# A change to a kernel

A Trainium2 kernel in Tile for eight cores. Each change is traced through the code before it is run; then its result is given, and at the end why.

## The inputs

From the reference program:

~~~python
D_MODEL = 1024
BATCH = 1
SEQ = 128
DEPTH = 1
DEC_BATCH = 1
DEC_SEQ = 1024
PAST_LEN = 128
GRID_W = 64
N_DIR = 2
N_DN_HEADS = 8
DN_HEAD_DIM = 128
D_DN = N_DN_HEADS * DN_HEAD_DIM
D_RG = 1024
N_RG_BLOCKS = 8
RG_BLOCK = D_RG // N_RG_BLOCKS
D_MIX = D_DN + D_RG
CONV_W = 4
CONV_PAD_L = 2
CONV_PAD_R = CONV_W - 1 - CONV_PAD_L
CHUNK = 64
RG_C = 8.0
EPS = 1e-6
OFF_Z = 3 * D_DN
OFF_B = 4 * D_DN
OFF_A = OFF_B + N_DIR * N_DN_HEADS
OFF_RX = OFF_A + N_DIR * N_DN_HEADS
OFF_RG = OFF_RX + D_RG
D_IN = OFF_RG + D_RG
kernel_name = 'hybrid_deltanet_rglru_diffusion_step'
_drawn_inputs = setup_float32
def setup_float32(seed: int = 0) -> dict:
    key = jax.random.key(0)
    ks = jax.random.split(key, 23)
    f32 = jnp.float32
    nrm = lambda k, shape, s: s * jax.random.normal(k, shape, f32)
    L = DEPTH
    dt = jnp.exp(jax.random.uniform(ks[14], (L, N_DIR, N_DN_HEADS), f32, math.log(1e-3), math.log(1e-1)))
    u = jax.random.uniform(ks[22], (L, N_DIR, D_RG), f32, 0.9, 0.999)
    log_sig = jnp.log(u) / RG_C
    return {
        'x_prompt': nrm(ks[0], (BATCH, SEQ, D_MODEL), 1.0),
        'x_sample': nrm(ks[1], (DEC_BATCH, DEC_SEQ, D_MODEL), 1.0),
        'state_delta': nrm(ks[2], (DEC_BATCH, L, N_DIR, N_DN_HEADS, DN_HEAD_DIM, DN_HEAD_DIM), 0.3),
        'state_rglru': nrm(ks[3], (DEC_BATCH, L, N_DIR, D_RG), 0.5),
        'c': nrm(ks[4], (DEC_BATCH, D_MODEL), 1.0),
        'c_ctx': nrm(ks[5], (D_MODEL,), 1.0),
        'ada_w': nrm(ks[6], (L, D_MODEL, 3 * D_MODEL), D_MODEL ** -0.5),
        'ada_b': nrm(ks[7], (L, 3 * D_MODEL), 0.02),
        'pre_norm_w': 1.0 + nrm(ks[8], (L, D_MODEL), 0.02),
        'post_norm_w': 1.0 + nrm(ks[9], (L, D_MODEL), 0.02),
        'w_in': nrm(ks[10], (L, D_MODEL, D_IN), D_MODEL ** -0.5),
        'w_out': nrm(ks[11], (L, D_MIX, D_MODEL), D_MIX ** -0.5),
        'dn_conv_w': nrm(ks[12], (L, CONV_W, 3 * D_DN), CONV_W ** -0.5),
        'dn_a_log': jnp.log(jax.random.uniform(ks[13], (L, N_DIR, N_DN_HEADS), f32, 1.0, 16.0)),
        'dn_dt_bias': dt + jnp.log(-jnp.expm1(-dt)),
        'dn_norm_w': 1.0 + nrm(ks[15], (L, DN_HEAD_DIM), 0.02),
        'rg_conv_w': nrm(ks[16], (L, CONV_W, D_RG), CONV_W ** -0.5),
        'rg_conv_b': nrm(ks[17], (L, D_RG), 0.01),
        'rg_w_r': nrm(ks[18], (L, N_DIR, N_RG_BLOCKS, RG_BLOCK, RG_BLOCK), RG_BLOCK ** -0.5),
        'rg_b_r': nrm(ks[19], (L, N_DIR, D_RG), 0.01),
        'rg_w_i': nrm(ks[20], (L, N_DIR, N_RG_BLOCKS, RG_BLOCK, RG_BLOCK), RG_BLOCK ** -0.5),
        'rg_b_i': nrm(ks[21], (L, N_DIR, D_RG), 0.01),
        'rg_lam': log_sig - jnp.log(-jnp.expm1(log_sig)),
    }
def setup_float32(seed=0):
    import zlib
    import numpy as np
    out = dict(_drawn_inputs(seed))
    spreads = {}
    factors = {'state_delta': 4.599,
     'state_rglru': 5.957,
     'post_norm_w': 15.892,
     'dn_norm_w': 27.297,
     'rg_conv_b': 3.656,
     'rg_b_r': 44.057,
     'rg_b_i': 8.0}
    for name, (base, spread) in spreads.items():
        noise = np.random.default_rng([zlib.crc32(name.encode()), seed]).standard_normal(out[name].shape)
        drawn = base * np.exp(spread * noise) if base else spread * noise
        out[name] = __import__('jax').numpy.asarray(drawn.astype(out[name].dtype))
    for name, factor in factors.items():
        out[name] = (out[name] * factor).astype(out[name].dtype)
    return out
def setup_inputs():
    return {k: jnp.asarray(v).astype(jnp.bfloat16) for k, v in setup_float32(0).items()}
~~~

## The kernel

This version passes the check below. Parts that the changes do not touch are left out, as marked.

~~~python
import math
import ml_dtypes
import numpy as np
import concourse.bass as bass
from concourse import mybir
from concourse.libnrt import PhysicalAddress
from concourse.replica_groups import get_dma_mask_from_physical, logical_to_physical_core_id
BF = mybir.dt.bfloat16
F32 = mybir.dt.float32
AF = mybir.ActivationFunctionType
ALU = mybir.AluOpType
C8 = ("core_a", "core_b", "hbm")
GROUPS = [list(range(8))]
EPS = 1e-6
LEVELS = (2, 4, 8, 16, 32, 64)
def input_shard_spec():
    return {
        "x_sample": (None, C8, None),
        "state_delta": (None, None, None, C8, None, None),
        "state_rglru": (None, None, None, C8),
        "ada_w": (None, None, C8),
        "ada_b": (None, C8),
# ... lines 23 to 61 left out
def _pos():
    quarter = 256
    freqs = np.exp(-math.log(10000.0) * np.arange(quarter, dtype=np.float32) / quarter)
    ar = np.arange(16, dtype=np.float32)[:, None] * freqs[None]
    ac = np.arange(64, dtype=np.float32)[:, None] * freqs[None]
    row = np.concatenate([np.sin(ar), np.cos(ar)], 1)
    col = np.concatenate([np.sin(ac), np.cos(ac)], 1)
    rows = np.repeat(row, 64, 0).reshape(8, 128, 512).transpose(1, 0, 2)
    cols = np.concatenate([col, col], 0)
    return (np.ascontiguousarray(rows).astype(ml_dtypes.bfloat16), cols.astype(ml_dtypes.bfloat16))
def kernel(tc, ins, outs):
    nc = tc.nc
    V, S, G, T = nc.vector, nc.scalar, nc.gpsimd, nc.tensor
    pid = nc.partition_id()
    cnp, coff = _consts()
    rows_np, cols_np = _pos()
    c_dram = nc.inline_tensor(cnp, name="kconst")
    pr_dram = nc.inline_tensor(rows_np, name="kposr")
    pc_dram = nc.inline_tensor(cols_np, name="kposc")
    NCC = cnp.shape[1]
# ... lines 82 to 87 left out
    def alloc(name, shape, dt, at=None):
        size = int(np.prod(shape[1:])) * mybir.dt.size(dt)
        size = (size + 31) // 32 * 32
        if at is None:
            at = pos[0]
            pos[0] += size
        return sb.tile(shape, dt, name=name, offset=at)
    def ps(dt=F32, n=512):
        return pm.tile([128, n], dt, name="m", tag="m")
    def ts(dt=F32, n=512):
        return po.tile([128, n], dt, name="o", tag="o")
    e1 = pos[0]
    XG = [alloc("xg%d" % h, [128, 8, 576], BF) for h in range(2)]
    ADA = alloc("ada", [128, 8, 384], BF)
    PER = alloc("per", [128, 512], BF)
    PEC = alloc("pec", [128, 512], BF)
    XS = [alloc("xs%d" % h, [128, 4, 144], BF) for h in range(2)]
    pos[0] = e1 + 32768
    WO = alloc("wo", [128, 16, 1024], BF, at=e1)
    e2 = pos[0]
    HT = alloc("ht", [128, 8, 1152], BF)
    WBA = alloc("wba", [128, 8, 32], BF)
    WA = [alloc("w%d" % g, [128, 8, 128], BF) for g in range(4)]
    pos[0] += 512
    WZ = alloc("wz", [128, 2, 8, 128], BF)
    W = [WA[g][:] for g in range(4)] + [WZ[:, g] for g in range(2)]
    e3 = pos[0]
    RAW = [alloc("raw%d" % r, [128, 1158], BF) for r in range(4)]
    SQ = [alloc("sq%d" % d, [128, 1152], BF) for d in range(2)]
    TI = [alloc("ti%d" % d, [128, 1152], BF, at=(e3 + 4 * 2336, e3)[d]) for d in (0, 1)]
    BX = [alloc("bx%d" % d, [128, 1152], BF, at=e3 + 2336 * (1 + d)) for d in (0, 1)]
    ID = alloc("id", [128, 128], BF)
    CN = alloc("cn", [128, NCC], BF)
    C = {n: CN[:, o:o + w] for n, (o, w) in coff.items()}
    C["ident"] = ID[:]
    CF = alloc("cf", [128, 5, 128], F32)
    KQ = alloc("kq", [128, 2, 1152], BF)
    eV = pos[0]
    VT = alloc("vt", [128, 1152], BF)
    RECV1 = alloc("recv1", [128, 8, 128], BF, at=eV)
    ZS = alloc("zs", [128, 1152], BF)
    GS = alloc("gs", [128, 1152], BF)
    XF = alloc("xf", [128, 1152], BF)
    PA = alloc("pa", [32, 128], BF)
    PB = alloc("pb", [32, 128], BF)
    PC = alloc("pc", [4, 3, 128], BF)
    AB = alloc("ab", [1, 4], BF)
    X = alloc("x", [128, 1024], BF)
    e7 = pos[0]
    XP = alloc("xp", [16, 1024], BF)
    XPF = alloc("xpf", [128, 1024], BF, at=e7)
    WRI = alloc("wri", [128, 2, 2, 128], BF)
    ST = alloc("st", [128, 2, 9, 128], BF)
    r8 = "(k p) -> k p"
    Y_ = nc.sync
    poolord = tc.manual_schedule(engines={mybir.EngineType.Pool, mybir.EngineType.Activation, mybir.EngineType.PE,
                                          mybir.EngineType.SP})
    poolord.__enter__()
    S.dma_start(out=PEC[:], in_=pc_dram[:, :])
    Y_.dma_start(out=X[:], in_=ins["x_sample"][0])
    S.dma_start(out=ID[:], in_=c_dram[:, 0:128])
    Y_.dma_start(out=PER[:], in_=pr_dram[:, bass.ds(pid, 1), :].rearrange("p o c -> p (o c)"))
    G.dma_start(out=PA[0:8, :], in_=ins["c_ctx"][:].rearrange(r8, p=128))
    S.dma_start(out=PA[8:16, :], in_=ins["c"][0].rearrange(r8, p=128))
    Y_.dma_start(out=XP[:], in_=ins["x_prompt"][0, bass.ds(pid * 16, 16), :])
    G.dma_start(out=PA[16:19, :], in_=ins["ada_b"][0].rearrange(r8, p=128))
    G.dma_start(out=PA[19:27, :], in_=ins["pre_norm_w"][0].rearrange(r8, p=128))
    Y_.dma_start(out=ADA[:], in_=ins["ada_w"][0].rearrange("(k p) c -> p k c", p=128))
    win = ins["w_in"][0]
    def wload(g):
        base = (1024, 0, 2048, 4128, 3072, 5152)[g]
        Y_.dma_start(out=W[g],
                     in_=win[:, base:base + 1024][:, bass.ds(pid * 128, 128)].rearrange("(k p) c -> p k c", p=128))
    def loads1():
        Y_.dma_start(out=PC[:], in_=ins["dn_conv_w"][0].rearrange("t (g c) -> t g c", g=3)[:, :, bass.ds(pid * 128, 128)])
        Y_.dma_start(out=AB[:, 0:2], in_=ins["dn_a_log"][0].rearrange("d o -> o d"))
        Y_.dma_start(out=AB[:, 2:4], in_=ins["dn_dt_bias"][0].rearrange("d o -> o d"))
        Y_.dma_start(out=PB[0:4, :], in_=ins["rg_conv_w"][0])
        Y_.dma_start(out=PB[4:5, :], in_=ins["rg_conv_b"][:, :])
        Y_.dma_start(out=PB[5:7, :], in_=ins["rg_b_r"][0])
        Y_.dma_start(out=PB[7:9, :], in_=ins["rg_b_i"][0])
        Y_.dma_start(out=PB[9:11, :], in_=ins["rg_lam"][0])
        Y_.dma_start(out=PB[11:13, :], in_=ins["state_rglru"][0, 0])
        Y_.dma_start(out=PB[13:14, :], in_=ins["dn_norm_w"][:, :])
        Y_.dma_start(out=PB[14:22, :], in_=ins["post_norm_w"][0].rearrange(r8, p=128))
    loads1()
    Y_.dma_start(out=CN[:], in_=c_dram[:, :])
    Y_.dma_start(out=WBA[:], in_=win[:, 4096:4128].rearrange("(k p) c -> p k c", p=128))
    def loads2():
        for g in (0, 1, 3, 2, 4, 5):
            wload(g)
        Y_.dma_start(out=WRI[:, 0], in_=ins["rg_w_r"][0, :, 0].rearrange("d k j -> k d j"))
        Y_.dma_start(out=WRI[:, 1], in_=ins["rg_w_i"][0, :, 0].rearrange("d k j -> k d j"))
        Y_.dma_start(out=ST[:, 0, 0, :], in_=ins["state_delta"][0, 0, 0, 0])
        Y_.dma_start(out=ST[:, 1, 7, :], in_=ins["state_delta"][0, 0, 1, 0])
        Y_.dma_start(out=XPF[:], in_=ins["x_prompt"][0])
        for q in range(4):
            kk = (8, 12, 0, 4)[q]
            Y_.dma_start(out=WO[:, kk:kk + 4, :],
                         in_=ins["w_out"][0, kk * 128:(kk + 4) * 128, :].rearrange("(k p) c -> p k c", p=128))
    NH = alloc("nh", [128, 12], F32)
    PH = alloc("ph", [128, 12], F32)
    V.memset(NH[:], -0.5)
    V.memset(PH[:], 0.5)
    BCON = alloc("bcon", [128, 2], F32)
    V.memset(BCON[:], 128.0 * EPS * EPS)
    PAc = alloc("pac", [128, 32], F32)
    SC = alloc("sc", [128, 2, 8], BF)
    MY = alloc("my", [128, 6], F32)
    MOD = alloc("mod", [128, 8, 6], F32)
    SS = alloc("ss", [128, 2], F32)
    RSTD = alloc("rstd", [128, 2], F32)
    JUNK = alloc("junk", [128, 1024], BF)
    DG = alloc("dg", [128, 144], BF)
    GRP = ((0, 4), (4, 8), (8, 9))
    e4 = pos[0]
    PBUF = {}
    for g, (a, b_) in enumerate(GRP):
        for b in LEVELS:
            PBUF[g, b] = alloc("pl%d_%d" % (g, b), [128, 2, b_ - a, 128], BF)
    UW = alloc("uw", [128, 9, 2, 2, 128], BF, at=e4)
    AQ = alloc("aq", [128, 8, 4, 128], BF, at=e4 + 9216)
    V.memset(SS[:], 1.0)
    S.activation(RSTD[:, 0:1], SS[:, 0:1], AF.Silu)
    for lo, hi in ((0, 2), (1026, 1029), (1157, 1158)):
        for r in range(4):
            G.memset(RAW[r][:, lo:hi], 0.0)
    V.tensor_tensor(X[:, 0:512], X[:, 0:512], PER[:], ALU.add)
    V.tensor_tensor(X[:, 512:1024], X[:, 512:1024], PEC[:], ALU.add)
    S.activation(JUNK[:], X[:], AF.Square, accum_out=SS[:, 0:1])
    S.activation(JUNK[0:16, :], XP[:], AF.Square, accum_out=SS[0:16, 1:2])
    for c, m in ((0, 128), (1, 16)):
        G.tensor_scalar(RSTD[0:m, c:c + 1], SS[0:m, c:c + 1], 1.0 / 1024, EPS, ALU.mult, ALU.add)
        G.tensor_tensor(RSTD[0:m, c:c + 1], RSTD[0:m, c:c + 1], NH[0:m, 0:1], ALU.pow)
    tpa = ps(BF, 1024)
    T.transpose(tpa[:, 0:27], PA[0:27, :], C["ident"][0:27, 0:27])
    S.activation(SC[:].rearrange("p a b -> p (a b)"), tpa[:, 0:16], AF.Silu)
    V.tensor_scalar(DG[:, 0:128], C["ident"], RSTD[:, 0:1], None, ALU.mult)
    V.tensor_scalar(DG[0:16, 128:144], C["ident"][0:16, 0:16], RSTD[0:16, 1:2], None, ALU.mult)
    ccx = tc.collective(replica_groups=GROUPS, shared_outs=[XG[0][:], XG[1][:], MOD[:]], sems=3)
    cc = ccx.__enter__()
    xincs = []
    def xsend(h):
        for kk in (0, 2):
            p = ps()
            for k in (kk, kk + 1):
                f = slice((h * 4 + k) * 128, (h * 4 + k + 1) * 128)
                o = (k - kk) * 144
                T.matmul(p[:, o:o + 128], X[:, f], DG[:, 0:128], start=True, stop=True)
            for k in (kk, kk + 1):
                f = slice((h * 4 + k) * 128, (h * 4 + k + 1) * 128)
                o = (k - kk) * 144
                T.matmul(p[:, o + 128:o + 144], XP[:, f], DG[0:16, 128:144], start=True, stop=True)
            dst = XS[h][:, kk:kk + 2, :].rearrange("p k c -> p (k c)")
            if kk == 0:
                V.tensor_copy(dst, p[:, 0:288])
            else:
                S.copy(dst, p[:, 0:288])
        xincs.append(cc.remote_dma_broadcast_einops(XG[h][:], XS[h][:].rearrange("p k c -> p (k c)"),
                                                    remote_sem=cc.sems[h], repeat="R p f -> S p R f"))
    V.tensor_copy(PAc[:, 0:11], tpa[:, 16:27])
    xsend(0)
    pmod = ps()
    for jb in range(3):
        for k in range(8):
            T.matmul(pmod[:, jb * 2:jb * 2 + 2], ADA[:, k, jb * 128:(jb + 1) * 128], SC[:, :, k],
                     start=(k == 0), stop=(k == 7))
    V.tensor_tensor(MY[:].rearrange("p (a b) -> p a b", a=3), pmod[:, 0:6].rearrange("p (a b) -> p a b", a=3),
                    PAc[:, 0:3].unsqueeze(2).broadcast_to([128, 3, 2]), ALU.add)
    minc = cc.remote_dma_broadcast_einops(MOD[:], MY[:], remote_sem=cc.sems[2], repeat="R p f -> S p R f")
    xsend(1)
    V.tensor_copy(WA[0][:, 0, 0:1], XS[1][:, 0, 0:1])
    loads2()
    for j, n in enumerate(("LE", "GT", "GE", "LT", "ones")):
        G.tensor_copy(CF[:, j, :], C[n])
    for b in LEVELS[0:2]:
        G.memset(PBUF[0, b][:], 0.0)
    cc.wait_inc(cc.sems[2], minc, acquire=[MOD[:]])
    for h in range(2):
        cc.wait_inc(cc.sems[h], xincs[h], acquire=[XG[h][:]])
    ccx.__exit__(None, None, None)
    MODv = MOD[:].rearrange("p s (j a) -> p (s j) a", a=2)
    SCL = alloc("scl", [128, 8, 2], F32)
    V.scalar_tensor_tensor(SCL[:], MODv[:, 8:16, :], 1.0, PAc[:, 3:11].unsqueeze(2).broadcast_to([128, 8, 2]),
                           ALU.add, ALU.mult)
    for k in range(8):
        src = XG[k // 4]
        c0 = (k % 4) * 144
        o = HT[:, k, 0:1024].rearrange("p (r c) -> p r c", r=8)
        if k % 4 == 3:
            S.activation(o, src[:, :, c0:c0 + 128], AF.Identity, scale=SCL[:, k, 1:2], bias=MODv[:, k, 1:2])
        else:
            V.tensor_scalar(o, src[:, :, c0:c0 + 128], SCL[:, k, 1:2], MODv[:, k, 1:2], ALU.mult, ALU.add)
        V.tensor_scalar(HT[:, k, 1024:1152].rearrange("p (r c) -> p r c", r=8), src[:, :, c0 + 128:c0 + 144],
                        SCL[:, k, 0:1], MODv[:, k, 0:1], ALU.mult, ALU.add)
    tpc = ps(BF, 1024)
    for g in range(3):
        T.transpose(tpc[:, g * 4:g * 4 + 4], PC[0:4, g, :], C["ident"][0:4, 0:4])
    CW = alloc("cw", [128, 16], F32)
    V.tensor_copy(CW[:, 0:12], tpc[:, 0:12])
    tab = ps()
    T.matmul(tab[:, 0:4], C["ones"][0:1, :], AB[0:1, :], start=True, stop=True)
    ABC = alloc("abc", [128, 4], F32)
    V.tensor_copy(ABC[:], tab[:, 0:4])
    tpb = ps(BF, 1024)
    T.transpose(tpb[:, 0:22], PB[0:22, :], C["ident"][0:22, 0:22])
    PBc = alloc("pbc", [128, 24], F32)
    V.tensor_copy(PBc[:, 0:22], tpb[:, 0:22])
    V.tensor_copy(CW[:, 12:16], PBc[:, 0:4])
    CWG = (1, 0, 2, 3)
    eC = pos[0]
    CD = alloc("cd", [128, 4, 4, 128], BF)
    RECV2 = alloc("recv2", [128, 8, 128], BF, at=eC)
    for r in range(4):
        for t in range(4):
            (V if r < 2 else G).tensor_scalar(CD[:, r, t, :], C["ident"], CW[:, CWG[r] * 4 + t:CWG[r] * 4 + t + 1],
                                              None, ALU.mult)
    for b in LEVELS:
        for g in range(3):
            if g or b > 4:
                G.memset(PBUF[g, b][:], 0.0)
    CH = ((0, 512), (512, 512), (1024, 128))
    def roff(t0):
        return t0 + 2 if t0 < 1024 else t0 + 5
    def proj(g, evac, ch=CH):
        for t0, n in ch:
            p = ps()
            for k in range(8):
                T.matmul(p[:, 0:n], W[g][:, k, :], HT[:, k, t0:t0 + n], start=(k == 0), stop=(k == 7))
            evac(p, t0, n)
    def raw_evac(r):
        def f(p, t0, n):
            o = RAW[r][:, roff(t0):roff(t0) + n]
            if r == 0 or (t0 // 512) % 2 == 0:
                V.tensor_copy(o, p[:, 0:n])
            else:
                S.copy(o, p[:, 0:n])
        return f
    def conv(r, evac, later=None):
        for t0, n in CH:
            p = ps()
            for t in range(4):
                o = roff(t0) - 2 + t
                T.matmul(p[:, 0:n], CD[:, r, t, :], RAW[r][:, o:o + n], start=(t == 0), stop=(t == 3))
            if later is None:
                evac(p, t0, n)
            else:
                later.append((p, t0, n))
    def ba():
        p = ps()
        T.matmul(p[:, 0:288], C["zeros"], CN[:, 0:288], start=True, stop=False, skip_group_check=True)
        for i in range(9):
            for k in range(8):
                T.matmul(p[:, i * 32:(i + 1) * 32], HT[:, k, i * 128:(i + 1) * 128], WBA[:, k, :],
                         start=False, stop=(k == 7), skip_group_check=True)
        return p
    pba = ba()
    BA = alloc("ba", [128, 9, 4], F32)
    V.tensor_copy(BA[:], pba[:, 0:288].rearrange("p (i g h) -> p i g h", g=4, h=8)[:, :, :, bass.ds(pid, 1)]
                  .rearrange("p i g o -> p i (g o)"))
    BE = alloc("be", [128, 9, 2], F32)
    GG = alloc("gg", [128, 9, 2], F32)
    t1 = alloc("t1", [128, 9, 2], F32)
    t2 = alloc("t2", [128, 9, 2], F32)
    NEA = alloc("nea", [128, 2], F32)
    S.activation(BE[:], BA[:, :, 0:2], AF.Exp, scale=-1.0)
    V.tensor_scalar(BE[:], BE[:], 1.0, None, ALU.add)
    V.reciprocal(BE[:], BE[:])
    V.tensor_tensor(t1[:], BA[:, :, 2:4], ABC[:, 2:4].unsqueeze(1).broadcast_to([128, 9, 2]), ALU.add)
    V.scalar_tensor_tensor(t2[:], t1[:], -1.0, t1[:], ALU.mult, ALU.min)
    S.activation(t2[:], t2[:], AF.Exp)
    S.activation(NEA[:], ABC[:, 0:2], AF.Exp)
    SPL = alloc("spl", [128, 4], F32)
    V.scalar_tensor_tensor(SPL[:, 0:2], PBc[:, 9:11], -1.0, PBc[:, 9:11], ALU.mult, ALU.min)
    S.activation(SPL[:, 0:2], SPL[:, 0:2], AF.Exp)
    S.activation(t2[:], t2[:], AF.Ln, bias=1.0)
    S.activation(SPL[:, 0:2], SPL[:, 0:2], AF.Ln, bias=1.0)
    V.scalar_tensor_tensor(t1[:], t1[:], 0.0, t2[:], ALU.max, ALU.add)
    V.scalar_tensor_tensor(GG[:], t1[:], -1.0, NEA[:].unsqueeze(1).broadcast_to([128, 9, 2]), ALU.mult, ALU.mult)
    HC = alloc("hc", [128, 4], F32)
    V.tensor_scalar(SPL[:, 2:4], PBc[:, 9:11], -1.0, 0.0, ALU.mult, ALU.max)
    V.tensor_tensor(SPL[:, 0:2], SPL[:, 0:2], SPL[:, 2:4], ALU.add)
    V.tensor_scalar(HC[:, 0:2], SPL[:, 0:2], -4.0, None, ALU.mult)
    V.tensor_scalar(HC[:, 2:4], SPL[:, 0:2], 2.0, None, ALU.mult)
    proj(0, raw_evac(0))
    proj(1, raw_evac(1), CH[0:1])
    def silu_sq(p, t0, n):
        S.activation(KQ[:, 0, t0:t0 + n], p[:, 0:n], AF.Silu)
        S.activation(SQ[0][:, t0:t0 + n], KQ[:, 0, t0:t0 + n], AF.Square)
    conv(0, silu_sq)
    KT = alloc("kt", [128, 9, 128], BF)
    eT = pos[0]
    TOK = alloc("tok", [128, 9, 3, 128], BF)
    RECVP = alloc("recvp", [128, 8, 256], BF, at=eT)
    KD = alloc("kd", [128, 9, 2, 128], BF)
    proj(3, raw_evac(3), CH[0:1])
    def ktrans(a, b_):
        n = b_ - a
        p = ps(BF, 1024)
        for i in range(n):
            T.transpose(p[:, i * 128:(i + 1) * 128], KQ[:, 0, (a + i) * 128:(a + i + 1) * 128], C["ident"])
        V.tensor_copy(KT[:, a:b_, :].rearrange("p i c -> p (i c)"), p[:, 0:n * 128])
    def vtrans(a, b_):
        n = b_ - a
        pv = ps(BF, 1024)
        for i in range(n):
            T.transpose(pv[:, i * 128:(i + 1) * 128], VT[:, (a + i) * 128:(a + i + 1) * 128], C["ident"])
        V.tensor_tensor(TOK[:, a:b_, 1, :], pv[:, 0:n * 128].rearrange("p (i c) -> p i c", c=128),
                        IK[:, a:b_].unsqueeze(2).broadcast_to([128, n, 128]), ALU.mult)
    pg = ts()
    for j, (m, d) in enumerate(((0, 0), (1, 0), (4, 0), (2, 1), (3, 1), (4, 1))):
        T.matmul(pg[:, j * 9:(j + 1) * 9], CF[:, m, :], GG[:, :, d], start=True, stop=True)
    EX = alloc("ex", [128, 6, 9], F32)
    S.activation(EX[:].rearrange("p a b -> p (a b)"), pg[:, 0:54], AF.Exp)
    e5 = pos[0]
    RG_ = alloc("rmat", [128, 2, 9, 128], BF)
    TR = [alloc("tr%d" % d, [128, 1152], F32, at=(e5, e2 + 18432)[d]) for d in (0, 1)]
    AA = [alloc("aa%d" % d, [128, 1152], F32, at=(e2 + 23040, e4 + 21504)[d]) for d in (0, 1)]
# ... lines 406 to 408 left out
    D = alloc("d", [128, 9, 4, 128], BF)
    NA = alloc("na", [128, 2, 2, 9, 128], BF)
    def decay(i):
        p = ts()
        for d, (m, ng) in enumerate((("GT", "NEGF"), ("LT", "NEGB"))):
            o = d * 256
            T.matmul(p[:, o:o + 128], C["ident"], C[ng], start=True, stop=False)
            T.matmul(p[:, o:o + 128], C[m], RG_[:, d, i, :], start=False, stop=True)
            T.matmul(p[:, o + 128:o + 256], C["ones"], RG_[:, d, i, :], start=True, stop=True)
        S.activation(D[:, i].rearrange("p a c -> p (a c)"), p[:], AF.Exp)
    SK = alloc("sk", [128, 9], F32)
    RK2 = alloc("rk2", [128, 9], F32)
    IK = alloc("ik", [128, 9], F32)
    GAM = alloc("gam", [128, 2, 9], F32)
    KDS = alloc("kds", [128, 2, 9], F32)
    NEG = alloc("neg", [128, 2, 9], F32)
    def gram_k(a, b_):
        pk = ps()
        for i in range(a, b_):
            sl = slice(i * 128, (i + 1) * 128)
            T.matmul(pk[:, (i - a) * 128:(i - a + 1) * 128], KQ[:, 0, sl], KQ[:, 0, sl], start=True, stop=True)
        for i in range(a, b_):
            for d in (0, 1):
                V.scalar_tensor_tensor(NA[:, d, 0, i, :], pk[:, (i - a) * 128:(i - a + 1) * 128], GAM[:, d, i:i + 1],
                                       D[:, i, 2 * d, :], ALU.mult, ALU.mult)
    def gram_q(a, b_):
        n = b_ - a
        for d in (0, 1):
            G.tensor_tensor(D[:, a:b_, 2 * d, :], D[:, a:b_, 2 * d, :],
                            GAM[:, d, a:b_].unsqueeze(2).broadcast_to([128, n, 128]), ALU.mult)
        pk = ps()
        for i in range(a, b_):
            sl = slice(i * 128, (i + 1) * 128)
            T.matmul(pk[:, (i - a) * 128:(i - a + 1) * 128], KQ[:, 0, sl], KQ[:, 1, sl], start=True, stop=True)
        for d in (0, 1):
            V.tensor_tensor(NA[:, d, 1, a:b_, :], pk[:, 0:n * 128].rearrange("p (i c) -> p i c", c=128),
                            D[:, a:b_, 2 * d, :], ALU.mult)
    e6 = pos[0]
    XX = alloc("xx", [128, 2, 9, 128], BF)
    YY = alloc("yy", [128, 2, 9, 128], BF)
    def half(tile, a, n, b, own, w=9):
        ap = tile[:]
        off = a * 128 + (0 if own else b)
        ds_ = w * 128 + (b if own else -b)
        return bass.AP(ap.tensor, ap.offset + off, [ap.ap[0], [ds_, 2], [2 * b, n * 64 // b], [1, b]])
    def half1(tile, d, i, b, own):
        e = d if own else 1 - d
        return tile[:, d, i, :].rearrange("p (q two b) -> p q two b", two=2, b=b)[:, :, e, :]
    def tri_init(g):
        a, b_ = GRP[g]
# ... lines 459 to 469 left out
    def tri_p(g, b):
        a, b_ = GRP[g]
        n = b_ - a
        PL = PBUF[g, b]
        pp = ts()
        for d in (0, 1):
            for i in range(n):
                o = (d * n + i) * 64
                T.matmul(pp[:, o:o + 64].rearrange("p (q b) -> p q b", b=b), NA[:, d, 0, a + i, :],
                         half1(XX, d, a + i, b, True), start=True, stop=True)
        m = C["ML%d" % b].rearrange("p (d c) -> p d c", d=2).unsqueeze(2).broadcast_to([128, 2, n, 64])
        for d in (0, 1):
            V.tensor_tensor(PL[:, d, :, :].rearrange("p n (q two b) -> p n q two b", two=2, b=b)[:, :, :, d, :],
                            pp[:, d * n * 64:(d + 1) * n * 64].rearrange("p (n q b) -> p n q b", n=n, b=b),
                            C["ML%d" % b][:, d * 64:(d + 1) * 64].rearrange("p (q b) -> p q b", b=b)
                            .unsqueeze(1).broadcast_to([128, n, 64 // b, b]), ALU.mult)
    def tri_u(g, b):
        a, b_ = GRP[g]
        n = b_ - a
        PL = PBUF[g, b]
        flat = lambda t: t[:, 0:2 * n * 64].rearrange("p (d q b) -> p d q b", d=2, b=b)
        py = ts()
        T.matmul(flat(py), C["ident"], half(YY, a, n, b, False), start=True, stop=False, skip_group_check=True)
        for d in (0, 1):
            for i in range(n):
                o = (d * n + i) * 64
                T.matmul(py[:, o:o + 64].rearrange("p (q b) -> p q b", b=b), PL[:, d, i, :],
                         half1(YY, d, a + i, b, False), start=False, stop=True, skip_group_check=True)
        if b < 64:
            px = ts()
            for d in (0, 1):
                for i in range(n):
                    o = (d * n + i) * 64
                    T.matmul(px[:, o:o + 64].rearrange("p (q b) -> p q b", b=b), YY[:, d, a + i, :],
                             half1(PL, d, i, b, True), start=True, stop=True)
            xo = half(XX, a, n, b, True)
            V.tensor_tensor(xo, flat(px), xo, ALU.add)
        S.copy(half(YY, a, n, b, False), flat(py))
# ... lines 508 to 514 left out
    V.tensor_tensor(GAM[:], BE[:].rearrange("p i d -> p d i"), RK2[:].unsqueeze(1).broadcast_to([128, 2, 9]), ALU.mult)
    G.tensor_tensor(IK[:], SK[:], PH[:, 0:9], ALU.pow)
    gram_k(0, 4)
    for i in range(4, 8):
        decay(i)
    gram_k(4, 8)
    decay(8)
    proj(1, raw_evac(1), CH[1:2])
    gram_k(8, 9)
    tri_init(0)
    proj(1, raw_evac(1), CH[2:3])
    ktrans(0, 8)
    tri_init(1)
# ... lines 528 to 532 left out
    for d in (0, 1):
        G.tensor_tensor(KD[:, :, d, :], KT[:], KDS[:, d, :].unsqueeze(2).broadcast_to([128, 9, 128]), ALU.mult)
        G.tensor_tensor(TOK[:, 0:8, 2 * d, :], KT[:, 0:8, :], NEG[:, d, 0:8].unsqueeze(2).broadcast_to([128, 8, 128]), ALU.mult)
    for b in LEVELS:
        for g in range(3):
            tri_p(g, b)
        for g in range(3):
            tri_u(g, b)
    proj(3, raw_evac(3), CH[1:3])
    conv(3, lambda p, t0, n: S.activation(XF[:, t0:t0 + n], p[:, 0:n], AF.Identity, bias=PBc[:, 4:5]))
    HB = alloc("hb", [128, 4], F32)
    V.tensor_scalar(HB[:], PBc[:, 5:9], 0.5, None, ALU.mult)
    for d in (0, 1):
        for t0, n in CH:
            for w, dst in ((0, TR), (1, TI)):
                p = ps()
                T.matmul(p[:, 0:n], WRI[:, w, d, :], XF[:, t0:t0 + n], start=True, stop=True)
                S.activation(dst[d][:, t0:t0 + n], p[:, 0:n], AF.Tanh, scale=0.5, bias=HB[:, 2 * w + d:2 * w + d + 1])
    conv(1, lambda p, t0, n: S.activation(KQ[:, 1, t0:t0 + n], p[:, 0:n], AF.Silu))
    proj(2, raw_evac(2))
    conv(2, lambda p, t0, n: S.activation(VT[:, t0:t0 + n], p[:, 0:n], AF.Silu))
    for a, b_ in GRP:
        vtrans(a, b_)
    for a, b_ in GRP:
        gram_q(a, b_)
    for a, b_ in GRP[0:2]:
        for d in (0, 1):
            e = D[:, a:b_, 2 * d + 1, :]
            G.tensor_tensor(e, e, KQ[:, 1, a * 128:b_ * 128].rearrange("p (i c) -> p i c", c=128), ALU.mult)
    S.activation(SQ[1][:], KQ[:, 1, :], AF.Square, scale=math.sqrt(128.0 * 128.0 * EPS))
    pqs = ps()
    for i in range(9):
        T.matmul(pqs[:, i:i + 1], SQ[1][:, i * 128:(i + 1) * 128], C["ones"][:, 0:1], start=True, stop=True)
    QS = alloc("qs", [128, 9], F32)
    V.tensor_scalar(QS[:], pqs[:, 0:9], 1.0 / 128, 128.0 * EPS * EPS, ALU.mult, ALU.add)
    def post(i, act=False):
        p = ts()
        for d in (0, 1):
            if i < 8:
                T.matmul(p[:, d * 256:(d + 1) * 256], YY[:, d, i, :],
                         TOK[:, i, d:d + 2, :].rearrange("p a c -> p (a c)"), start=True, stop=True)
            else:
                o = d * 256 + (128 if d == 0 else 0)
                T.matmul(p[:, o:o + 128], YY[:, d, i, :], TOK[:, i, 1, :], start=True, stop=True)
        if i < 8:
            V.tensor_copy(UW[:, i].rearrange("p d a c -> p (d a c)"), p[:])
        else:
            for d in (0, 1):
                o = d * 256 + (128 if d == 0 else 0)
                V.tensor_copy(UW[:, i, d, 1 - d, :], p[:, o:o + 128])
            return
        pa = ts()
        T.matmul(pa[:, 256:512].rearrange("p (d c) -> p d c", d=2), C["ident"], D[:, i, 1::2, :], start=True, stop=False,
                 skip_group_check=True)
        for d in (0, 1):
            w = UW[:, i, d, d, :]
            T.matmul(pa[:, d * 128:(d + 1) * 128], w, KD[:, i, d, :], start=False, stop=True, skip_group_check=True)
            T.matmul(pa[:, 256 + d * 128:384 + d * 128], w, NA[:, d, 1, i, :], start=False, stop=True, skip_group_check=True)
        (S.copy if act else V.tensor_copy)(AQ[:, i].rearrange("p a c -> p (a c)"), pa[:])
    rgacts = []
    for d in (0, 1):
        rgacts.append(lambda d=d: S.activation(AA[d][:], TR[d][:], AF.Exp, scale=HC[:, d:d + 1], bias=HC[:, d:d + 1]))
        rgacts.append(lambda d=d: S.activation(TR[d][:], TR[d][:], AF.Tanh, scale=HC[:, 2 + d:3 + d],
                                               bias=HC[:, 2 + d:3 + d]))
    for d in (0, 1):
        rgacts.append(lambda d=d: S.activation(BX[d][:], TR[d][:], AF.Sqrt, scale=0.25))
    actord = tc.manual_schedule(engines={mybir.EngineType.Activation})
    actord.__enter__()
    for d in (0, 1):
        G.tensor_scalar(TI[d][:], TI[d][:], 1.0, None, ALU.add)
        G.tensor_tensor(TI[d][:], TI[d][:], XF[:], ALU.mult)
    for f in rgacts:
        f()
    post(8)
    SDO = alloc("sdo", [128, 2, 128], BF)
    psd = ps()
    for d in (0, 1):
        T.matmul(psd[:, d * 128:(d + 1) * 128], KD[:, 8, d, :], UW[:, 8, d, 1 - d, :], start=True, stop=True)
    V.tensor_copy(SDO[:].rearrange("p d c -> p (d c)"), psd[:, 0:256])
    for n, i in enumerate((0, 7, 1, 6, 2, 5, 3, 4)):
        post(i, n >= 2)
    for j in range(7):
        for d in (0, 1):
            i = j if d == 0 else 7 - j
            nx = i + 1 if d == 0 else i - 1
            p = ts()
            T.matmul(p[:, 0:128], KD[:, i, d, :], UW[:, i, d, 1 - d, :], start=True, stop=False)
            T.matmul(p[:, 0:128], AQ[:, i, d, :], ST[:, d, i, :], start=False, stop=True)
            V.scalar_tensor_tensor(ST[:, d, nx, :], ST[:, d, i, :], EX[:, 3 * d + 2, i:i + 1], p[:, 0:128],
                                   ALU.mult, ALU.add)
    proj(4, lambda p, t0, n: S.activation(ZS[:, t0:t0 + n], p[:, 0:n], AF.Silu))
    proj(5, lambda p, t0, n: S.activation(GS[:, t0:t0 + n], p[:, 0:n], AF.Silu))
    S.activation(SS[:, 0:1], SS[:, 1:2], AF.Sqrt)
    RGS = alloc("rgs", [128, 2], BF)
    HH = BX
    for d in (0, 1):
        V.tensor_tensor(TI[d][:], BX[d][:], TI[d][:], ALU.mult)
        V.scalar_tensor_tensor(BX[d][:], AA[d][:], 1.0, TI[d][:], ALU.add, ALU.mult)
        h0 = PBc[:, 11 + d:12 + d]
        if d == 0:
            V.tensor_tensor_scan(HH[d][:, 0:1024], AA[d][:, 0:1024], BX[d][:, 0:1024], h0, ALU.mult, ALU.add)
            V.tensor_tensor_scan(HH[d][:, 1024:1152], AA[d][:, 1024:1152], BX[d][:, 1024:1152], 0.0, ALU.mult, ALU.add)
            V.tensor_copy(RGS[:, 0:1], HH[0][:, 1151:1152])
        else:
            V.tensor_tensor_scan(HH[d][:, 1023::-1], AA[d][:, 1023::-1], BX[d][:, 1023::-1], h0, ALU.mult, ALU.add)
            V.tensor_tensor_scan(HH[d][:, 1151:1023:-1], AA[d][:, 1151:1023:-1], BX[d][:, 1151:1023:-1], 0.0, ALU.mult, ALU.add)
            V.tensor_copy(RGS[:, 1:2], HH[1][:, 1024:1025])
    SEND1 = alloc("send1", [128, 8, 128], BF)
    SENDP = alloc("sendp", [128, 2, 128], BF)
    SEND2 = alloc("send2", [128, 8, 128], BF)
    V.tensor_tensor(HH[0][:], HH[0][:], HH[1][:], ALU.add)
    V.tensor_tensor(SEND1[:, :, 0:128], HH[0][:, 0:1024].rearrange("p (r c) -> p r c", c=128),
                    GS[:, 0:1024].rearrange("p (r c) -> p r c", c=128), ALU.mult)
    V.tensor_tensor(SENDP[:, 1, :], HH[0][:, 1024:1152], GS[:, 1024:1152], ALU.mult)
    def dn_out(a, b_):
        n = (b_ - a) * 128
        SO = alloc("so%d" % a, [128, n], BF, at=e6 + 256 * a)
        OT = alloc("ot%d" % a, [128, n], BF, at=e6 + 2304 + 256 * a)
        p = ts()
        for i in range(a, b_):
            o = p[:, (i - a) * 128:(i - a + 1) * 128]
            for d in (0, 1):
                T.matmul(o, UW[:, i, d, 1 - d, :], NA[:, d, 1, i, :], start=(i == a and d == 0), stop=False, skip_group_check=True)
        if a < 8:
            for i in range(a, b_):
                o = p[:, (i - a) * 128:(i - a + 1) * 128]
                for d in (0, 1):
                    T.matmul(o, ST[:, d, i, :], AQ[:, i, 2 + d, :], start=False, stop=False, skip_group_check=True)
        tok = slice(a * 128, b_ * 128)
        S.activation(SO[:, 0:n], p[:, 0:n], AF.Square)
        m = b_ - a
        p2 = ps()
        for i in range(m):
            T.matmul(p2[:, i:i + 1], SO[:, i * 128:(i + 1) * 128], C["ones"][:, 0:1], start=True, stop=True)
        F = alloc("f%d" % a, [128, 4], F32)
        V.scalar_tensor_tensor(F[:, 0:m], p2[:, 0:m], 1.0 / 128, QS[:, a:b_], ALU.mult, ALU.add)
        S.activation(F[:, 0:m], F[:, 0:m], AF.Sqrt)
        V.reciprocal(F[:, 0:m], F[:, 0:m])
        DF = alloc("df%d" % a, [128, n], BF, at=e6 + 4608 + 256 * a)
        for i in range(m):
            V.tensor_scalar(DF[:, i * 128:(i + 1) * 128], C["ident"], F[:, i:i + 1], None, ALU.mult)
        FA = ps()
        T.matmul(FA[:, 0:n], C["ones"], DF[:], start=True, stop=True)
        V.scalar_tensor_tensor(OT[:, 0:n], p[:, 0:n], PBc[:, 13:14], ZS[:, tok], ALU.mult, ALU.mult)
        if a < 8:
            V.tensor_tensor(SEND2[:, a:b_, :], OT[:, 0:n].rearrange("p (r c) -> p r c", c=128),
                            FA[:, 0:n].rearrange("p (r c) -> p r c", c=128), ALU.mult)
        else:
            V.tensor_tensor(SENDP[:, 0, :], OT[:, 0:n], FA[:, 0:n], ALU.mult)
    dn_out(8, 9)
    dn_out(0, 4)
    dn_out(4, 8)
    prg = ps(BF, 1024)
    T.transpose(prg[0:2, 0:128], RGS[:], C["ident"])
    RGT = alloc("rgt", [2, 128], BF)
    V.tensor_copy(RGT[:], prg[0:2, 0:128])
    actord.__exit__(None, None, None)
    GP = alloc("gp", [128, 8, 2], F32)
    V.tensor_tensor(GP[:], MODv[:, 16:24, :], PBc[:, 14:22].unsqueeze(2).broadcast_to([128, 8, 2]), ALU.mult)
    GR = alloc("gr", [128, 2, 1024], BF)
    GDT = alloc("gdt", [128, 16, 128], BF)
    for w in (1, 0):
        for h in (0, 1):
            p = ps()
            for k in range(4):
                G.tensor_scalar(GDT[:, w * 8 + h * 4 + k, :], C["ident"], GP[:, h * 4 + k, w:w + 1], None, ALU.mult)
                T.matmul(p[:, k * 128:(k + 1) * 128], C["ones"], GDT[:, w * 8 + h * 4 + k, :], start=True, stop=True)
            S.copy(GR[:, w, h * 512:(h + 1) * 512], p[:])
    a2a = "R p S f -> S p R f"
    def exchange(recv, send):
        with tc.collective(replica_groups=GROUPS, shared_outs=[recv[:]], sems=1) as cc:
            (rs,) = cc.sems
            inc = cc.remote_dma_broadcast_einops(recv[:], send[:], remote_sem=rs, rearrange=a2a)
            cc.wait_inc(rs, inc, acquire=[recv[:]])
    GSD = alloc("gsd", [128, 8, 256], BF, at=e4 + 17408)
    GRG = alloc("grg", [2, 8, 128], BF)
    GYP = alloc("gyp", [128, 8, 128], BF, at=e3 + 4 * 2336 + 2304)
    YPB = alloc("ypb", [128, 128], BF)
# ... lines 711 to 743 left out
    SX = alloc("sx", [128, 8], F32)
    def rms_factor(c, halves):
        if halves:
            V.tensor_scalar(SX[:, c + 2:c + 3], SX[:, c:c + 1], SX[:, c + 1:c + 2], EPS, ALU.add, ALU.add)
        else:
            V.tensor_scalar(SX[:, c + 2:c + 3], SX[:, c:c + 1], EPS, None, ALU.add)
        S.activation(SX[:, c + 2:c + 3], SX[:, c + 2:c + 3], AF.Sqrt)
        V.reciprocal(SX[:, c + 2:c + 3], SX[:, c + 2:c + 3])
    FIN = alloc("fin", [128, 1024], BF, at=e5)
# ... lines 753 to 756 left out
    YB = alloc("yb", [128, 512], BF, at=e3 + 8192)
# ... lines 758 to 761 left out
    GFIN = [alloc("gfin%d" % h, [128, 8, 512], BF, at=e2 + 8192 * h) for h in range(2)]
# ... lines 763 to 781 left out
        S.dma_start(out=outs[1][0][:, h * 512:(h + 1) * 512].rearrange("(r p) c -> p r c", r=8), in_=GFIN[h][:])
    FP = alloc("fp", [128, 1024], BF, at=e6 + 6912)
# ... lines 784 to 793 left out
~~~

## The check

Each version is built for the chip and then run in the instruction-level simulator with its race detector on. The run must end, and the outputs must be finite and agree with the reference within bounds. A version can fail by a data race, a semaphore race, a deadlock, NaN or inf, wrong values, a read of memory that it has not written, or a refusal by the build. The simulator fills memory that was never written with NaN and refuses most reads of bytes that still belong to an earlier tile. Tile gives a tile its slot at its first write; tiles of one tag take their slots in the order in which the code first writes them, while other ready work may be reordered; a deadlock over slots is found when the kernel is built.

## Change 1, to the kernel above

~~~diff
--- before.py
+++ after.py
@@ -154,6 +154,7 @@
     G.dma_start(out=PA[19:27, :], in_=ins["pre_norm_w"][0].rearrange(r8, p=128))
     Y_.dma_start(out=ADA[:], in_=ins["ada_w"][0].rearrange("(k p) c -> p k c", p=128))
     win = ins["w_in"][0]
+    Y_.dma_start(out=WBA[:], in_=win[:, 4096:4128].rearrange("(k p) c -> p k c", p=128))
     def wload(g):
         base = (1024, 0, 2048, 4128, 3072, 5152)[g]
         Y_.dma_start(out=W[g],
@@ -170,11 +171,12 @@
         Y_.dma_start(out=PB[11:13, :], in_=ins["state_rglru"][0, 0])
         Y_.dma_start(out=PB[13:14, :], in_=ins["dn_norm_w"][:, :])
         Y_.dma_start(out=PB[14:22, :], in_=ins["post_norm_w"][0].rearrange(r8, p=128))
+    wload(0)
     loads1()
-    Y_.dma_start(out=CN[:], in_=c_dram[:, :])
-    Y_.dma_start(out=WBA[:], in_=win[:, 4096:4128].rearrange("(k p) c -> p k c", p=128))
     def loads2():
-        for g in (0, 1, 3, 2, 4, 5):
+        wload(1)
+        Y_.dma_start(out=CN[:], in_=c_dram[:, :])
+        for g in (3, 2, 4, 5):
             wload(g)
         Y_.dma_start(out=WRI[:, 0], in_=ins["rg_w_r"][0, :, 0].rearrange("d k j -> k d j"))
         Y_.dma_start(out=WRI[:, 1], in_=ins["rg_w_i"][0, :, 0].rearrange("d k j -> k d j"))
@@ -195,7 +197,7 @@
     SC = alloc("sc", [128, 2, 8], BF)
     MY = alloc("my", [128, 6], F32)
     MOD = alloc("mod", [128, 8, 6], F32)
-    SS = alloc("ss", [128, 2], F32)
+    SS = alloc("ss", [128, 4], F32)
     RSTD = alloc("rstd", [128, 2], F32)
     JUNK = alloc("junk", [128, 1024], BF)
     DG = alloc("dg", [128, 144], BF)
@@ -214,10 +216,13 @@
             G.memset(RAW[r][:, lo:hi], 0.0)
     V.tensor_tensor(X[:, 0:512], X[:, 0:512], PER[:], ALU.add)
     V.tensor_tensor(X[:, 512:1024], X[:, 512:1024], PEC[:], ALU.add)
-    S.activation(JUNK[:], X[:], AF.Square, accum_out=SS[:, 0:1])
-    S.activation(JUNK[0:16, :], XP[:], AF.Square, accum_out=SS[0:16, 1:2])
+    S.activation(JUNK[:, 0:512], X[:, 0:512], AF.Square, scale=1.0 / 32, accum_out=SS[:, 0:1])
+    V.scalar_tensor_tensor(JUNK[:, 512:1024], X[:, 512:1024], 1.0 / 1024, X[:, 512:1024], ALU.mult, ALU.mult,
+                           accum_out=SS[:, 2:3])
+    S.activation(JUNK[0:16, 0:512], XP[:, 0:512], AF.Square, scale=1.0 / 32, accum_out=SS[0:16, 1:2])
+    S.activation(JUNK[0:16, 0:512], XP[:, 512:1024], AF.Square, scale=1.0 / 32, accum_out=SS[0:16, 3:4])
     for c, m in ((0, 128), (1, 16)):
-        G.tensor_scalar(RSTD[0:m, c:c + 1], SS[0:m, c:c + 1], 1.0 / 1024, EPS, ALU.mult, ALU.add)
+        V.tensor_scalar(RSTD[0:m, c:c + 1], SS[0:m, c:c + 1], SS[0:m, c + 2:c + 3], EPS, ALU.add, ALU.add)
         G.tensor_tensor(RSTD[0:m, c:c + 1], RSTD[0:m, c:c + 1], NH[0:m, 0:1], ALU.pow)
     tpa = ps(BF, 1024)
     T.transpose(tpa[:, 0:27], PA[0:27, :], C["ident"][0:27, 0:27])
@@ -256,12 +261,26 @@
                     PAc[:, 0:3].unsqueeze(2).broadcast_to([128, 3, 2]), ALU.add)
     minc = cc.remote_dma_broadcast_einops(MOD[:], MY[:], remote_sem=cc.sems[2], repeat="R p f -> S p R f")
     xsend(1)
-    V.tensor_copy(WA[0][:, 0, 0:1], XS[1][:, 0, 0:1])
+    V.tensor_copy(WA[1][:, 0, 0:1], XS[1][:, 0, 0:1])
     loads2()
-    for j, n in enumerate(("LE", "GT", "GE", "LT", "ones")):
-        G.tensor_copy(CF[:, j, :], C[n])
-    for b in LEVELS[0:2]:
-        G.memset(PBUF[0, b][:], 0.0)
+    ONE1 = alloc("one1", [1, 128], BF)
+    V.memset(ONE1[:], 1.0)
+    WB4 = alloc("wb4", [128, 8, 4], BF)
+    V.tensor_copy(WB4[:].unsqueeze(3), WBA[:].rearrange("p k (g h) -> p k g h", h=8)[:, :, :, bass.ds(pid, 1)])
+    tpc = ps(BF, 1024)
+    for g in range(3):
+        T.transpose(tpc[:, g * 4:g * 4 + 4], PC[0:4, g, :], C["ident"][0:4, 0:4])
+    CW = alloc("cw", [128, 16], F32)
+    V.tensor_copy(CW[:, 0:12], tpc[:, 0:12])
+    tab = ps()
+    T.matmul(tab[:, 0:4], ONE1[:], AB[0:1, :], start=True, stop=True)
+    ABC = alloc("abc", [128, 4], F32)
+    V.tensor_copy(ABC[:], tab[:, 0:4])
+    tpb = ps(BF, 1024)
+    T.transpose(tpb[:, 0:22], PB[0:22, :], C["ident"][0:22, 0:22])
+    PBc = alloc("pbc", [128, 24], F32)
+    V.tensor_copy(PBc[:, 0:22], tpb[:, 0:22])
+    V.tensor_copy(CW[:, 12:16], PBc[:, 0:4])
     cc.wait_inc(cc.sems[2], minc, acquire=[MOD[:]])
     for h in range(2):
         cc.wait_inc(cc.sems[h], xincs[h], acquire=[XG[h][:]])
@@ -280,20 +299,10 @@
             V.tensor_scalar(o, src[:, :, c0:c0 + 128], SCL[:, k, 1:2], MODv[:, k, 1:2], ALU.mult, ALU.add)
         V.tensor_scalar(HT[:, k, 1024:1152].rearrange("p (r c) -> p r c", r=8), src[:, :, c0 + 128:c0 + 144],
                         SCL[:, k, 0:1], MODv[:, k, 0:1], ALU.mult, ALU.add)
-    tpc = ps(BF, 1024)
-    for g in range(3):
-        T.transpose(tpc[:, g * 4:g * 4 + 4], PC[0:4, g, :], C["ident"][0:4, 0:4])
-    CW = alloc("cw", [128, 16], F32)
-    V.tensor_copy(CW[:, 0:12], tpc[:, 0:12])
-    tab = ps()
-    T.matmul(tab[:, 0:4], C["ones"][0:1, :], AB[0:1, :], start=True, stop=True)
-    ABC = alloc("abc", [128, 4], F32)
-    V.tensor_copy(ABC[:], tab[:, 0:4])
-    tpb = ps(BF, 1024)
-    T.transpose(tpb[:, 0:22], PB[0:22, :], C["ident"][0:22, 0:22])
-    PBc = alloc("pbc", [128, 24], F32)
-    V.tensor_copy(PBc[:, 0:22], tpb[:, 0:22])
-    V.tensor_copy(CW[:, 12:16], PBc[:, 0:4])
+    for j, n in enumerate(("LE", "GT", "GE", "LT", "ones")):
+        G.tensor_copy(CF[:, j, :], C[n])
+    for b in LEVELS[0:2]:
+        G.memset(PBUF[0, b][:], 0.0)
     CWG = (1, 0, 2, 3)
     eC = pos[0]
     CD = alloc("cd", [128, 4, 4, 128], BF)
@@ -333,18 +342,18 @@
                 evac(p, t0, n)
             else:
                 later.append((p, t0, n))
-    def ba():
-        p = ps()
-        T.matmul(p[:, 0:288], C["zeros"], CN[:, 0:288], start=True, stop=False, skip_group_check=True)
+    pk3 = [ps() for _ in CH]
+    pba = ps()
+    for k in range(8):
+        for (t0, n), p in zip(CH, pk3):
+            T.matmul(p[:, 0:n], W[0][:, k, :], HT[:, k, t0:t0 + n], start=(k == 0), stop=(k == 7))
         for i in range(9):
-            for k in range(8):
-                T.matmul(p[:, i * 32:(i + 1) * 32], HT[:, k, i * 128:(i + 1) * 128], WBA[:, k, :],
-                         start=False, stop=(k == 7), skip_group_check=True)
-        return p
-    pba = ba()
+            T.matmul(pba[:, i * 4:(i + 1) * 4], HT[:, k, i * 128:(i + 1) * 128], WB4[:, k, :],
+                     start=(k == 0 and i == 0), stop=(k == 7), skip_group_check=True)
+    for (t0, n), p in zip(CH, pk3):
+        (S.copy if t0 == 512 else V.tensor_copy)(RAW[0][:, roff(t0):roff(t0) + n], p[:, 0:n])
     BA = alloc("ba", [128, 9, 4], F32)
-    V.tensor_copy(BA[:], pba[:, 0:288].rearrange("p (i g h) -> p i g h", g=4, h=8)[:, :, :, bass.ds(pid, 1)]
-                  .rearrange("p i g o -> p i (g o)"))
+    V.tensor_copy(BA[:].rearrange("p i g -> p (i g)"), pba[:, 0:36])
     BE = alloc("be", [128, 9, 2], F32)
     GG = alloc("gg", [128, 9, 2], F32)
     t1 = alloc("t1", [128, 9, 2], F32)
@@ -369,7 +378,6 @@
     V.tensor_tensor(SPL[:, 0:2], SPL[:, 0:2], SPL[:, 2:4], ALU.add)
     V.tensor_scalar(HC[:, 0:2], SPL[:, 0:2], -4.0, None, ALU.mult)
     V.tensor_scalar(HC[:, 2:4], SPL[:, 0:2], 2.0, None, ALU.mult)
-    proj(0, raw_evac(0))
     proj(1, raw_evac(1), CH[0:1])
     def silu_sq(p, t0, n):
         S.activation(KQ[:, 0, t0:t0 + n], p[:, 0:n], AF.Silu)
@@ -538,6 +546,11 @@
             tri_p(g, b)
         for g in range(3):
             tri_u(g, b)
+    actord = tc.manual_schedule(engines={mybir.EngineType.Activation})
+    actord.__enter__()
+    for d in (0, 1):
+        G.tensor_scalar(TI[d][:], TI[d][:], 1.0, None, ALU.add)
+        G.tensor_tensor(TI[d][:], TI[d][:], XF[:], ALU.mult)
     proj(3, raw_evac(3), CH[1:3])
     conv(3, lambda p, t0, n: S.activation(XF[:, t0:t0 + n], p[:, 0:n], AF.Identity, bias=PBc[:, 4:5]))
     HB = alloc("hb", [128, 4], F32)
@@ -596,11 +609,6 @@
                                                bias=HC[:, 2 + d:3 + d]))
     for d in (0, 1):
         rgacts.append(lambda d=d: S.activation(BX[d][:], TR[d][:], AF.Sqrt, scale=0.25))
-    actord = tc.manual_schedule(engines={mybir.EngineType.Activation})
-    actord.__enter__()
-    for d in (0, 1):
-        G.tensor_scalar(TI[d][:], TI[d][:], 1.0, None, ALU.add)
-        G.tensor_tensor(TI[d][:], TI[d][:], XF[:], ALU.mult)
     for f in rgacts:
         f()
     post(8)
@@ -644,11 +652,15 @@
     V.tensor_tensor(SEND1[:, :, 0:128], HH[0][:, 0:1024].rearrange("p (r c) -> p r c", c=128),
                     GS[:, 0:1024].rearrange("p (r c) -> p r c", c=128), ALU.mult)
     V.tensor_tensor(SENDP[:, 1, :], HH[0][:, 1024:1152], GS[:, 1024:1152], ALU.mult)
-    def dn_out(a, b_):
+    p2 = ps()
+    DNP = []
+    SO = [alloc("so%d" % a, [128, (b_ - a) * 128], BF, at=e6 + 256 * a) for a, b_ in GRP]
+    OT = [alloc("ot%d" % a, [128, (b_ - a) * 128], BF, at=e6 + 2304 + 256 * a) for a, b_ in GRP]
+    DF = [alloc("df%d" % a, [128, (b_ - a) * 128], BF, at=e6 + 4608 + 256 * a) for a, b_ in GRP]
+    for g, (a, b_) in enumerate(GRP):
         n = (b_ - a) * 128
-        SO = alloc("so%d" % a, [128, n], BF, at=e6 + 256 * a)
-        OT = alloc("ot%d" % a, [128, n], BF, at=e6 + 2304 + 256 * a)
         p = ts()
+        DNP.append(p)
         for i in range(a, b_):
             o = p[:, (i - a) * 128:(i - a + 1) * 128]
             for d in (0, 1):
@@ -658,30 +670,29 @@
                 o = p[:, (i - a) * 128:(i - a + 1) * 128]
                 for d in (0, 1):
                     T.matmul(o, ST[:, d, i, :], AQ[:, i, 2 + d, :], start=False, stop=False, skip_group_check=True)
-        tok = slice(a * 128, b_ * 128)
-        S.activation(SO[:, 0:n], p[:, 0:n], AF.Square)
-        m = b_ - a
-        p2 = ps()
-        for i in range(m):
-            T.matmul(p2[:, i:i + 1], SO[:, i * 128:(i + 1) * 128], C["ones"][:, 0:1], start=True, stop=True)
-        F = alloc("f%d" % a, [128, 4], F32)
-        V.scalar_tensor_tensor(F[:, 0:m], p2[:, 0:m], 1.0 / 128, QS[:, a:b_], ALU.mult, ALU.add)
-        S.activation(F[:, 0:m], F[:, 0:m], AF.Sqrt)
-        V.reciprocal(F[:, 0:m], F[:, 0:m])
-        DF = alloc("df%d" % a, [128, n], BF, at=e6 + 4608 + 256 * a)
-        for i in range(m):
-            V.tensor_scalar(DF[:, i * 128:(i + 1) * 128], C["ident"], F[:, i:i + 1], None, ALU.mult)
+        S.activation(SO[g][:], p[:, 0:n], AF.Square)
+        for i in range(a, b_):
+            T.matmul(p2[:, i:i + 1], SO[g][:, (i - a) * 128:(i - a + 1) * 128], C["ones"][:, 0:1], start=True, stop=True)
+    F = alloc("f", [128, 9], F32)
+    V.scalar_tensor_tensor(F[:], p2[:, 0:9], 1.0 / 128, QS[:], ALU.mult, ALU.add)
+    G.tensor_tensor(F[:], F[:], NH[:, 0:9], ALU.pow)
+    for g, (a, b_) in enumerate(GRP):
+        for i in range(a, b_):
+            o = DF[g][:, (i - a) * 128:(i - a + 1) * 128]
+            if g == 0:
+                S.activation(o, C["ident"], AF.Copy, scale=F[:, i:i + 1])
+            else:
+                V.tensor_scalar(o, C["ident"], F[:, i:i + 1], None, ALU.mult)
+    for g, (a, b_) in enumerate(GRP):
+        n = (b_ - a) * 128
         FA = ps()
-        T.matmul(FA[:, 0:n], C["ones"], DF[:], start=True, stop=True)
-        V.scalar_tensor_tensor(OT[:, 0:n], p[:, 0:n], PBc[:, 13:14], ZS[:, tok], ALU.mult, ALU.mult)
+        T.matmul(FA[:, 0:n], C["ones"], DF[g][:], start=True, stop=True)
+        V.scalar_tensor_tensor(OT[g][:], DNP[g][:, 0:n], PBc[:, 13:14], ZS[:, a * 128:b_ * 128], ALU.mult, ALU.mult)
         if a < 8:
-            V.tensor_tensor(SEND2[:, a:b_, :], OT[:, 0:n].rearrange("p (r c) -> p r c", c=128),
+            V.tensor_tensor(SEND2[:, a:b_, :], OT[g][:].rearrange("p (r c) -> p r c", c=128),
                             FA[:, 0:n].rearrange("p (r c) -> p r c", c=128), ALU.mult)
         else:
-            V.tensor_tensor(SENDP[:, 0, :], OT[:, 0:n], FA[:, 0:n], ALU.mult)
-    dn_out(8, 9)
-    dn_out(0, 4)
-    dn_out(4, 8)
+            V.tensor_tensor(SENDP[:, 0, :], OT[g][:], FA[:, 0:n], ALU.mult)
     prg = ps(BF, 1024)
     T.transpose(prg[0:2, 0:128], RGS[:], C["ident"])
     RGT = alloc("rgt", [2, 128], BF)
~~~

### Trace

1. The hunks, in order.
- WBA's load moves ahead of `def wload`.
- `wload(0)` goes before `loads1()`. CN's load moves inside `loads2()`, after `wload(1)`.
- SS grows from two to four columns.
- The sums of squares split into halves on S and V. RSTD's first step moves from G to V.
- The gate copy goes from WA[0] to WA[1].
- ONE1 and WB4 are new; the tpc, tab and tpb work moves before the waits on `cc.sems`; the CF copies and the PBUF[0, 2] and PBUF[0, 4] memsets move after HT.
- `ba()` and `proj(0, ...)` become one loop over k with `pk3` and `pba`, four tiles of tag "m".
- `actord` and the four G operations on TI move from after `rgacts` to just after the LEVELS loop.
- `dn_out` becomes loops with one `p2`, three held `ts()` tiles, lists SO, OT, DF and one F.

2. Loads. `W` and `WBA` are allocated well above their new loads, and `win` is defined on the line before WBA's. Does `wload(0)` need the gate that was `V.tensor_copy(WA[0][:, 0, 0:1], XS[1][:, 0, 0:1])`? That copy only delayed the weight traffic. With WA[1] it is a V write followed by the DMA of `wload(1)`, a tracked write after write. CN is now loaded after that. Who reads CN before then? Up to `loads2()` only `C["ident"]` is used, and it was rebound to `ID[:]`, loaded separately. The tab matmul, which used `C["ones"]`, now takes `ONE1[:]`, filled by `V.memset(ONE1[:], 1.0)`. The CF copies come later still in the code.

3. Sums of squares. For the first 512 columns S applies scale 1/32 before Square, so each term is x²/1024. V computes (x/1024)·x for the other 512. The sum plus EPS equals the old `SS/1024 + EPS`. For c=1, m=16 the columns are 1 and 3, written by the two XP activations on rows 0:16. `V.memset(SS[:], 1.0)` covers all four columns first. JUNK[0:16, 0:512] is rewritten in order by S, while V writes JUNK[:, 512:1024]; disjoint. The later `S.activation(SS[:, 0:1], SS[:, 1:2], AF.Sqrt)` finds 1.0 or a positive sum. Values hold.

4. The block before the waits. tpc reads PC, tab reads AB, tpb reads PB, all loaded by `loads1()`. WB4 reads WBA with 8 k × 4 groups at head pid; its dims are [128, 8, 4, 1] on both sides. PBc and CW keep their names, and HT's users come after. PAc was already written before `xsend(0)`. Nothing is read early here.

5. The joint projection. At k=0 three matmuls open the three banks of `pk3` (512, 512 and 128 columns), then i=0 opens `pba` with start=True. Are i=1..8 at k=0, with start=False, adding to stale data? The Trainium skill's PSUM page says a matmul with `first_mm` clears the bits of the whole 2 KiB bank over the quadrants written, so columns 4 to 35 find clear bits and overwrite. At k=4 every column has its bit set and adds; at k=7 the last add lands. The order on TensorE is issue order for PSUM writes. The 36 columns then go to BA as 9×4, the same (i, g) layout as before. Four "m" tiles are live together; the pool's bufs are in the left-out lines 82 to 87, so this count cannot be closed from print. RAW[0] is written in three pieces at 2, 514 and 1029, the same bytes as `raw_evac(0)`.

6. The moved TI operations. The code after the change reads, in order:
`G.tensor_scalar(TI[d][:], TI[d][:], 1.0, None, ALU.add)`
`G.tensor_tensor(TI[d][:], TI[d][:], XF[:], ALU.mult)`
then `proj(3, ...)`, then `conv(3, lambda ... S.activation(XF[:, t0:t0 + n], ...))`, then the loop with `((0, TR), (1, TI))` and `S.activation(dst[d][:, t0:t0 + n], ..., AF.Tanh, ...)`. Who writes TI[0] before the first G read? The printed code has one producer of TI, that Tanh loop, and it stands below. TI[0] is placed at `e3 + 4 * 2336`. Four RAW tiles take 1158·2 = 2316, padded to 2336 each, so this is SQ[0]'s address, and SQ[0] was written under its own name by `silu_sq`. TI[1] sits at `e3`, RAW[0]'s address, written by the evacuations of step 5. Under the name TI, neither has been written.

7. Could a dependency still push the G operations behind the Tanh? Dependencies follow the order of the code: G reads TI, and the later S write is a write after read, so S waits for G and not the reverse. `poolord` also keeps Pool in code order. XF has the same problem: its only printed writer is the lambda of `conv(3, ...)`, and no `at=` places another tile on XF. So for d=0 the first operation reads bytes that are SQ[0]'s, and the second reads XF, never written. For d=1 the read falls on RAW[0]'s bytes. Lines 528 to 532 and 459 to 469 are left out, but conv(3) and the Tanh loop are whole and printed below the block.

8. Were the simulator to tolerate the read, the result would still break: Tanh overwrites TI at d=0 and 1, and `V.tensor_tensor(TI[d][:], BX[d][:], TI[d][:], ALU.mult)` would use tanh alone, without (tanh+1)·XF. That is a second, later fault from the same move.

9. The output stage. SO occupies e6 to e6+2304 (1024, 1024, 256 bytes), OT the next 2304, DF ends at e6+6912, where FP starts. F has nine columns, written from p2[:, 0:9], all nine set by the three groups; `NH[:, 0:9]` fits in 12. `pow` with -0.5 replaces Sqrt and reciprocal on SBUF operands, so G touches no PSUM. p2's repeated start=True clears bits and not data, so earlier columns stay. Three held "o" tiles plus none other inside the loop; the bufs are again unseen.

10. Ranking. The read of TI and XF before any write is certain in every schedule, since code order itself puts the reader first. Slot counts in steps 5 and 9 are only possible faults. The forecast is a refusal of a read of unwritten memory, or of bytes another tile left, at the moved `G.tensor_scalar` on TI[0]; wrong values would only be met behind it.

Verdict before the run: it reads memory that it has not written, or goes out of bounds (chance of passing: 3 in 100).

### Result

The version read memory that it had not written, or went out of bounds.

~~~text
concourse.bass_interp.WorkerFailure: Worker process crashed during simulation: 1 (exit code 1), 2 (exit code 1), 3 (exit code 1), 4 (exit code 1), 5 (exit code 1), 6 (exit code 1), 7 (exit code 1), 8 (exit code 1)
Worker 1 raised RuntimeError: Attempt to read data for sbuf tensor ti1_132 (id: 28) accessed memory that's potentially conflicting with
- raw0_125 (line 94, id: 21)
(The other workers' errors are in this exception's `raised`, and on stderr.)
~~~

## Trying a fix

Step 6 found it: `ti1_132` is TI[1], placed at `e3`, and `raw0_125` is RAW[0], owner of those bytes. The message stops at TI[1] rather than TI[0]. The G pair must follow conv(3) and both Tanh writes; `actord` can stay moved.

~~~diff
--- before.py
+++ after.py
@@ -549,7 +549,4 @@
     actord = tc.manual_schedule(engines={mybir.EngineType.Activation})
     actord.__enter__()
-    for d in (0, 1):
-        G.tensor_scalar(TI[d][:], TI[d][:], 1.0, None, ALU.add)
-        G.tensor_tensor(TI[d][:], TI[d][:], XF[:], ALU.mult)
     proj(3, raw_evac(3), CH[1:3])
     conv(3, lambda p, t0, n: S.activation(XF[:, t0:t0 + n], p[:, 0:n], AF.Identity, bias=PBc[:, 4:5]))
@@ -562,4 +559,7 @@
                 T.matmul(p[:, 0:n], WRI[:, w, d, :], XF[:, t0:t0 + n], start=True, stop=True)
                 S.activation(dst[d][:, t0:t0 + n], p[:, 0:n], AF.Tanh, scale=0.5, bias=HB[:, 2 * w + d:2 * w + d + 1])
+    for d in (0, 1):
+        G.tensor_scalar(TI[d][:], TI[d][:], 1.0, None, ALU.add)
+        G.tensor_tensor(TI[d][:], TI[d][:], XF[:], ALU.mult)
     conv(1, lambda p, t0, n: S.activation(KQ[:, 1, t0:t0 + n], p[:, 0:n], AF.Silu))
     proj(2, raw_evac(2))
~~~

Both Tanh results and all of XF now have their writers above the G pair, so each G read waits for them, and the first write of TI[1] waits for RAW[0]'s last use in conv(0). No allocation changes. The pair precedes `gram_q` in the code but needs nothing from it, so no cycle arises. The remaining risk is a hidden fault in the output stage, chiefly the held "m" and "o" tiles whose slot counts are unseen; a pass is likelier. Chance of passing: 77 in 100.

The patched version passed the check.

The run confirms that moving the Pool pair below the Tanh loop clears the refusal and lets the rest of change 1 pass the simulator; the patched version was not run on a chip. The patch cures the order of producer and reader. It gives up only the place of the pair above `proj(3, ...)`. The pair still stands earlier than in the starting kernel, above all of the `gram_q` loop's Pool multiplies, and `actord` stays moved.

## Why change 1 failed

The deciding rule is the check's own: most reads of bytes that still belong to an earlier tile are refused, and Tile draws its dependencies from code order, so a producer that stands below its reader does not by itself hold the reader back. Before the change the pair stood after `conv(3, ...)` and after the Tanh loop, which protected both operands.

A chip would be harmed too (not run): G would work on stale bytes, then the Tanh would overwrite TI. `V.tensor_tensor(TI[d][:], BX[d][:], TI[d][:], ALU.mult)` would then lack the +1 and the factor XF.

The trace in hindsight. Step 6 decided it, with step 7 giving the direction of the dependency. Step 10 placed the refusal "at the moved `G.tensor_scalar` on TI[0]"; the message reports the d=1 case that step 7 listed. Why `TI[0]` over `SQ[0]` was not the one reported is not settled by print, and the other workers' errors are not shown. Step 6's "one producer of TI" is too narrow: the moved G lines and the later V multiply also write TI, though nothing printed writes it above the moved lines.

Step 7's "keeps Pool in code order" assumes `poolord` is still open; its exit is not printed. The patched version lacks the second fault of step 8, and its pass settles the slot doubts of steps 5 and 9.

To carry over. When an operation is moved up, find every write that its operands need, under each tile's own name, and check that each of them still stands above it in the code. A tile that shares its address with an earlier one is not written by the earlier tile's writes.
